# A change to a kernel

A Trainium2 kernel in Tile. Each change is traced through the code before it is run; then its result is given, and at the end why.

## The inputs

From the reference program:

~~~python
D_MODEL = 1024
BATCH = 1
SEQ = 2048
DEPTH = 1
CONV_CH = D_MODEL // 4
CONV_GROUPS = 4
CONV_WIDTH = 31
RET_VDIM = 64
RET_KDIM = RET_VDIM // 2
RET_HEADS = (3 * D_MODEL // 8) // RET_VDIM
RET_CHUNK = 128
ATT_HDIM = 64
ATT_HEADS = (3 * D_MODEL // 8) // ATT_HDIM
DILATED_BRANCHES = ((128, 1), (512, 4), (2048, 16))
ATT_BLOCK = 128
N_BUCKETS = 32
MAX_DISTANCE = 2048
D_FF = 4 * D_MODEL
EPS = 1e-6
ROPE_BASE = 10000.0
NEG_INF = -1e30
RET_W = RET_HEADS * RET_VDIM
ATT_W = ATT_HEADS * ATT_HDIM
MIX_W = CONV_CH + RET_W + ATT_W
IN_SIZES = (2 * CONV_CH, RET_HEADS * RET_KDIM, RET_HEADS * RET_KDIM, RET_W, RET_W, ATT_W, ATT_W, ATT_W)
IN_W = sum(IN_SIZES)
IN_SPLITS = [sum(IN_SIZES[:i + 1]) for i in range(len(IN_SIZES) - 1)]
kernel_name = "hybrid_conv_retention_dilated_attn"
F32 = jnp.float32
_drawn_inputs = setup_inputs
def setup_inputs(seed: int = 0) -> dict:
    key = jax.random.key(seed)
    ks = jax.random.split(key, 15)
    nrm = lambda k, shape: jax.random.normal(k, shape, F32)
    return {
        "x": nrm(ks[0], (BATCH, SEQ, D_MODEL)),
        "norm1_g": 1.0 + 0.02 * nrm(ks[1], (DEPTH, D_MODEL)),
        "w_in": nrm(ks[2], (DEPTH, D_MODEL, IN_W)) * D_MODEL ** -0.5,
        "conv_w": nrm(ks[3], (DEPTH, CONV_WIDTH, CONV_CH)) * CONV_WIDTH ** -0.5,
        "conv_b": 0.02 * nrm(ks[4], (DEPTH, CONV_CH)),
        "conv_g": 1.0 + 0.02 * nrm(ks[5], (DEPTH, CONV_CH)),
        "ret_g": 1.0 + 0.02 * nrm(ks[6], (DEPTH, RET_W)),
        "q_g": 1.0 + 0.02 * nrm(ks[7], (DEPTH, ATT_HDIM)),
        "k_g": 1.0 + 0.02 * nrm(ks[8], (DEPTH, ATT_HDIM)),
        "w_out": nrm(ks[9], (DEPTH, MIX_W, D_MODEL)) * MIX_W ** -0.5,
        "norm2_g": 1.0 + 0.02 * nrm(ks[10], (DEPTH, D_MODEL)),
        "w_ff1": nrm(ks[11], (DEPTH, D_MODEL, D_FF)) * D_MODEL ** -0.5,
        "w_ff2": nrm(ks[12], (DEPTH, D_FF, D_MODEL)) * D_FF ** -0.5,
        "rel_bias": 0.1 * nrm(ks[13], (N_BUCKETS, ATT_HEADS)),
    }
def setup_inputs(seed=0):
    import zlib
    import numpy as np
    out = dict(_drawn_inputs(seed))
    spreads = {}
    factors = {'norm1_g': 3.174,
     'conv_b': 19.315,
     'conv_g': 60.84,
     'ret_g': 7.328,
     'q_g': 8.0,
     'k_g': 8.0,
     'norm2_g': 10.65,
     'rel_bias': 23.417}
    for name, (base, spread) in spreads.items():
        noise = np.random.default_rng([zlib.crc32(name.encode()), seed]).standard_normal(out[name].shape)
        drawn = base * np.exp(spread * noise) if base else spread * noise
        out[name] = __import__('jax').numpy.asarray(drawn.astype(out[name].dtype))
    for name, factor in factors.items():
        out[name] = (out[name] * factor).astype(out[name].dtype)
    return out
~~~

## The kernel

This version passes the check below. Parts that the changes do not touch are left out, as marked.

~~~python
import math
from contextlib import ExitStack
import numpy as np
import concourse.bass as bass
from concourse import mybir
from concourse._compat import with_exitstack
F32 = mybir.dt.float32
F32R = mybir.dt.float32r
I32 = mybir.dt.int32
AF = mybir.ActivationFunctionType
ALU = mybir.AluOpType
AX = mybir.AxisListType
PSUM = bass.MemoryType.PSUM
DRAM = bass.MemoryType.DRAM
P = 128
D = 1024
KT = D // P
S = 2048
NT = S // P
FF = 4096
NF = FF // P
CONV = 256
TAPS = 31
HEADS = 6
W3 = 384
EPS = 1e-6
DILS = (1, 4, 16)
BIG = 1e30
TW = 384
HALF = 1024
GRP = 2
LEAD = 2
GAP = 2
WB = 8
LATER = 1000
CONV_A = (1, 0, 1, 0, 1)
CH = 512
@with_exitstack
def kernel_body(ctx, tc, x, xT, w_in, g1, g2, conv_w, conv_b, conv_g, ret_g, qk_g,
                             w_out, w_ff1, w_ff2, rel_bias, ident_c, bands_c, rope_c, decay_c,
                             causal_c, groups_c, outT):
    nc = tc.nc
    const = ctx.enter_context(tc.tile_pool(name="const", bufs=1))
    small = ctx.enter_context(tc.tile_pool(name="small", bufs=4))
    dram = ctx.enter_context(tc.tile_pool(name="dram", bufs=1, space=DRAM))
    qkT_d = [[dram.tile([P, 2, CH], F32, name=f"qkT_d{p}_{c}") for c in range(4)] for p in range(3)]
    v_d = dram.tile([S, W3], F32, name="v_d")
    o_d = [[dram.tile([S, 132], F32, name=f"o_d{b}_{p}") for p in range(3)] for b in range(3)]
    mix_d = [[dram.tile([P, HALF], F32, name=f"mix_d{k}_{h}") for h in range(2)] for k in range(KT)]
    band_d = dram.tile([HEADS * 3, P * TW], F32, name="band_d")
    def load_const(src, shape, name):
        t = const.tile(shape, F32, name=name)
        nc.sync.dma_start(out=t[:], in_=src)
        return t
    ident = load_const(ident_c, [P, P], "ident")
    ones = const.tile([P, 1], F32, name="ones")
    nc.vector.memset(ones[:], 1.0)
    g1t = load_const(g1, [P, KT], "g1t")
    g2t = load_const(g2, [P, KT], "g2t")
    rstd = const.tile([P, NT], F32, name="rstd")
    rhalf = const.tile([P, NT], F32, name="rhalf")
    power = const.tile([P, 1], F32, name="power")
    nc.vector.memset(power[:], -0.5)
    def rsqrt(y, x, n):
        nc.gpsimd.tensor_tensor(out=y, in0=x, in1=power[:].to_broadcast([P, n]), op=ALU.pow)
    def bc(ap, shape, axis):
        return ap.unsqueeze(axis).to_broadcast(shape)
    psA = ctx.enter_context(tc.tile_pool(name="psA", bufs=2, space=PSUM))
    consA = ctx.enter_context(tc.tile_pool(name="consA", bufs=1))
    stage = ctx.enter_context(tc.tile_pool(name="stage", bufs=3))
    proj = ExitStack()
    cv1 = proj.enter_context(tc.tile_pool(name="cv1", bufs=1))
    wp = proj.enter_context(tc.tile_pool(name="wp", bufs=48))
    hp = proj.enter_context(tc.tile_pool(name="hp", bufs=6))
    xp = proj.enter_context(tc.tile_pool(name="xp", bufs=2))
    first = ExitStack()
    rp = first.enter_context(tc.tile_pool(name="rp", bufs=2, side="right"))
    glu = ExitStack()
    cvw = glu.enter_context(tc.tile_pool(name="cvw", bufs=16, side="right"))
    cvp = glu.enter_context(tc.tile_pool(name="cvp", bufs=2, side="right"))
    def load_a(src, shape, name, pool=consA):
        t = pool.tile(shape, F32, name=name)
        nc.sync.dma_start(out=t[:], in_=src)
        return t
    def split_weights(c0, n, pool, tag):
        hi, lo = [], []
        for k0 in range(0, KT, 2):
            raw = stage.tile([P, 2, 512], F32, tag="raw", name=f"wraw{c0}_{k0}")
            nc.sync.dma_start(out=raw[:, :, :n],
                              in_=w_in[k0 * P:(k0 + 2) * P, c0:c0 + n].rearrange("(u p) c -> p u c", p=P))
            for u in range(2):
                k = k0 + u
                a = pool.tile([P, n], F32R, tag=tag, name=f"whi{c0}_{k}")
                b = pool.tile([P, n], F32R, tag=tag, name=f"wlo{c0}_{k}")
                nc.scalar.activation(out=a[:], in_=raw[:, u, :n], func=AF.Copy, scale=g1t[:, k:k + 1])
                nc.vector.scalar_tensor_tensor(out=b[:], in0=raw[:, u, :n], scalar=g1t[:, k:k + 1],
                                               in1=a[:].bitcast(F32), op0=ALU.mult, op1=ALU.subtract)
                hi.append(a)
                lo.append(b)
        return hi, lo
    xsrc = xT.rearrange("(k p) t -> p k t", p=P)
    def load_x(i):
        xs = xp.tile([P, KT, P], F32, tag="xs", name="xs")
        nc.sync.dma_start(out=xs[:], in_=xsrc[:, :, P * i:P * (i + 1)])
        return xs
    def load_xn(i):
        xn = cvp.tile([P, D], F32, tag="xn", name="xn", bufs=1)
        nc.sync.dma_start(out=xn[:], in_=x[i * P:(i + 1) * P, :])
        return xn
    def split_x(xs):
        hh = hp.tile([P, KT, P], F32R, tag="h", name="hh")
        hl = hp.tile([P, KT, P], F32R, tag="h", name="hl")
        nc.scalar.activation(out=hh[:], in_=xs[:], func=AF.Copy)
        nc.vector.tensor_tensor(out=hl[:], in0=xs[:], in1=hh[:].bitcast(F32), op=ALU.subtract)
        return hh, hl
    def gemm(ps, hs, ws):
        hh, hl = hs
        wh, wl = ws
        for k in range(KT):
            for m, (a, b) in enumerate(((hh, wh), (hh, wl), (hl, wh))):
                nc.tensor.matmul(ps, a[:, k, :], b[k][:], start=(k == 0 and m == 0), stop=(k == KT - 1 and m == 2))
    def bias_bands():
        rb = cv1.tile([33, HEADS], F32, name="rb")
        nc.vector.memset(rb[:], 1.0)
        nc.sync.dma_start(out=rb[0:32, :], in_=rel_bias)
        for b in range(3):
            bands = rp.tile([33, TW], F32, tag="rqk", name="bands")
            nc.sync.dma_start(out=bands[:], in_=bands_c[:, b, :])
            for h in range(HEADS):
                pb = psA.tile([P, 512], F32, tag="pt", name="pb")
                nc.tensor.matmul(pb[:, :TW], rb[:, h:h + 1].to_broadcast([33, P]), bands[:],
                                 start=True, stop=True)
                bt = rp.tile([P, TW], F32, tag="rtmp", name="bt")
# ... lines 134 to 137 left out
    def prefetch(i):
        hq[i] = split_x(x_first.pop(0) if x_first else load_x(i))
    w_conv = split_weights(0, 2 * CONV, cvw, "cw")
    xn_first = [load_xn(0)]
    x_first.append(load_x(1))
    xn_first.append(load_xn(1))
    w_ret = [split_weights(512 + g * W3, W3, wp, "w") for g in range(3)]
    bias_bands()
    cwt = load_a(conv_w, [P, 2, TAPS], "cwt", cv1)
    cbt = load_a(conv_b, [P, 2], "cbt", cv1)
    cgh = load_a(conv_g, [P, 2], "cgh", cv1)
    nc.vector.tensor_scalar(out=cgh[:], in0=cgh[:], scalar1=0.5, scalar2=None, op0=ALU.mult)
    grp = load_a(groups_c[:, 0:2], [P, 2], "grp", cv1)
    cbufs = []
# ... lines 152 to 159 left out
    st8 = consA.tile([P, 2, 64], F32, name="st8")
    nc.vector.memset(st8[:], 0.0)
    def conv_chunk(c):
        cbuf = cbufs[c]
        accs = [cv1.tile([P, CH], F32, tag=f"acc{j}", name=f"acc{j}")[:] for j in range(2)]
        for w in range(TAPS):
            for j in range(2):
                src = cbuf[:, j, w:w + CH]
                if w == 0:
                    nc.vector.tensor_scalar(out=accs[j], in0=src, scalar1=cwt[:, j, 0:1],
                                            scalar2=cbt[:, j:j + 1], op0=ALU.mult, op1=ALU.add)
                else:
                    nc.vector.scalar_tensor_tensor(out=accs[j], in0=src, scalar=cwt[:, j, w:w + 1],
                                                   in1=accs[j], op0=ALU.mult, op1=ALU.add)
            if w % 3 == 2:
                yield
        for _ in range(2):
            yield
        pm = psA.tile([P, 512], F32, tag="o", name="pm")
        for j in range(2):
            sq = cv1.tile([P, CH], F32, tag="tc", name="sqc")[:]
            nc.scalar.activation(out=sq, in_=accs[j], func=AF.Square)
            for q in range(4):
                nc.tensor.matmul(pm[:, (j * 4 + q) * 2:(j * 4 + q) * 2 + 2], sq[:, q * P:(q + 1) * P],
                                 grp[:], start=True, stop=True)
        ms = small.tile([P, 16], F32, tag="msc", name="msc", bufs=2)
        nc.vector.tensor_scalar(out=ms[:], in0=pm[:, 0:16], scalar1=EPS, scalar2=None, op0=ALU.add)
        rc = small.tile([P, 16], F32, tag="rc", name="rc", bufs=2)
        rsqrt(rc[:], ms[:], 16)
        for _ in range(2):
            yield
        for j in range(2):
            pr = psA.tile([P, 512], F32, tag="pt", name="pr")
            for q in range(4):
                for g in range(2):
                    cc = (j * 4 + q) * 2 + g
                    nc.tensor.matmul(pr[g * 64:(g + 1) * 64, q * P:(q + 1) * P],
                                     rc[:, cc:cc + 1].to_broadcast([P, 64]), ident[:],
                                     start=True, stop=True)
            hn = accs[j]
            nc.vector.scalar_tensor_tensor(out=hn, in0=accs[j], scalar=cgh[:, j:j + 1], in1=pr[:],
                                           op0=ALU.mult, op1=ALU.mult)
            th = cv1.tile([P, CH], F32, tag="tc", name="thc")[:]
# ... lines 203 to 205 left out
            nc.sync.dma_start(out=mix_d[j][c // 2][:, (c % 2) * CH:(c % 2 + 1) * CH], in_=th)
        yield
    def conv_part(i):
        hs = hq[i]
        xn = xn_first[i] if i < 2 else load_xn(i)
        ms = small.tile([P, 1], F32, tag="ms1", name="ms")
        nc.scalar.activation(out=xn[:], in_=xn[:], func=AF.Square, accum_out=ms[:])
        nc.vector.tensor_scalar(out=ms[:], in0=ms[:], scalar1=1.0 / D, scalar2=EPS, op0=ALU.mult, op1=ALU.add)
        rsqrt(rstd[:, i:i + 1], ms[:], 1)
        nc.vector.tensor_scalar(out=rhalf[:, i:i + 1], in0=rstd[:, i:i + 1], scalar1=0.5, scalar2=None,
                                op0=ALU.mult)
        ps = psA.tile([P, 512], F32, tag="mm", name="ps")
        gemm(ps[:], hs, w_conv)
        aa = cvp.tile([P, CONV], F32, tag="aa", name="aa")
        nc.scalar.activation(out=aa[:], in_=ps[:, 0:CONV], func=AF.Copy, scale=rhalf[:, i:i + 1])
        th = cvp.tile([P, CONV], F32, tag="th", name="th")
        nc.scalar.activation(out=th[:], in_=ps[:, CONV:2 * CONV], func=AF.Tanh, scale=rhalf[:, i:i + 1])
        nc.vector.scalar_tensor_tensor(out=aa[:], in0=th[:], scalar=1.0, in1=aa[:],
                                       op0=ALU.add, op1=ALU.mult)
        yield
        pt = psA.tile([P, 512], F32, tag="pt", name="ptc")
        for j in range(2):
            nc.tensor.transpose(pt[:, j * P:(j + 1) * P], aa[:, j * P:(j + 1) * P], ident[:])
        if i % 4 == 0:
            cbuf = cv1.tile([P, 2, TAPS - 1 + CH], F32, tag="cbuf", name="cbuf", bufs=2)
            if i == 0:
                nc.vector.memset(cbuf[:, :, 0:TAPS - 1], 0.0)
            else:
                nc.gpsimd.tensor_copy(out=cbuf[:, :, 0:TAPS - 1], in_=cbufs[-1][:, :, CH:CH + TAPS - 1])
            cbufs.append(cbuf)
        t0 = TAPS - 1 + (i % 4) * P
        nc.scalar.activation(out=cbufs[-1][:, :, t0:t0 + P],
                             in_=pt[:, 0:2 * P].rearrange("p (j t) -> p j t", j=2), func=AF.Copy)
        if i % 4 == 3:
            conv_work.append(conv_chunk(i // 4))
        yield
    def retain(i):
        hs = hq[i]
        rs = rstd[:, i:i + 1]
        rt = rp.tile([P, 2, 2, 32], F32, tag="rt", name="rt")
        nc.sync.dma_start(out=rt[:], in_=rope_c[i * P:(i + 1) * P])
        ps = psA.tile([P, 512], F32, tag="mm", name="ps")
        gemm(ps[:, :W3], hs, w_ret[0])
        raw = rp.tile([P, W3], F32, tag="raw", name="rraw", bufs=1)
        nc.scalar.activation(out=raw[:], in_=ps[:, :W3], func=AF.Copy, scale=rs)
        qk = rp.tile([P, W3], F32, tag="rqk", name="rqk")
        tmp = rp.tile([P, W3], F32, tag="rtmp", name="rtmp")
# ... lines 253 to 262 left out
        ps = psA.tile([P, 512], F32, tag="mm", name="ps")
        gemm(ps[:, :W3], hs, w_ret[1])
        vv = rp.tile([P, W3], F32, tag="rv", name="rv")
# ... lines 266 to 269 left out
        ps = psA.tile([P, 512], F32, tag="mm", name="ps")
        gemm(ps[:, :W3], hs, w_ret[2])
        sg = rp.tile([P, W3], F32, tag="rg", name="rg")
        th = rp.tile([P, W3], F32, tag="rtmp", name="rth")
# ... lines 274 to 278 left out
        pt = psA.tile([P, 512], F32, tag="pt", name="ptr")
# ... lines 280 to 282 left out
        kT = rp.tile([P, 2, P], F32, tag="rkT", name="rkT", bufs=1)
        nc.scalar.activation(out=kT[:, 0, :], in_=pt[:, P:2 * P], func=AF.Copy)
        nc.scalar.activation(out=kT[0:64, 1, :], in_=pt[0:64, 3 * P:4 * P], func=AF.Copy)
        qm = rp.tile([P, HEADS, P], F32, tag="rqm", name="rqm", bufs=1)
# ... lines 287 to 290 left out
        if i > 0:
            qT = rp.tile([P, 2, P], F32, tag="rqT", name="rqT", bufs=1)
# ... lines 293 to 295 left out
        sm = rp.tile([P, HEADS, P], F32, tag="rsm", name="rsm", bufs=1)
        for a, (h0, h1, n) in enumerate(((0, 4, P), (4, 6, 64))):
            sp = psA.tile([P, 512], F32, tag="s", name="rsp")
# ... lines 299 to 302 left out
        if i > 0:
            sd = rp.tile([P, HEADS, 64], F32, tag="rtmp", name="rsd")
# ... lines 305 to 309 left out
        po = psA.tile([P, 512], F32, tag="o", name="rpo")
# ... lines 311 to 316 left out
        if i < NT - 1:
            pk = psA.tile([P, 512], F32, tag="o", name="rpk")
# ... lines 319 to 323 left out
            for a in range(2):
# ... lines 325 to 327 left out
                nc.vector.tensor_scalar(out=st8[0:n, a, :], in0=st8[0:n, a, :], scalar1=decay[0:n, 3, a:a + 1],
                                        scalar2=None, op0=ALU.mult)
        sq = rp.tile([P, W3], F32, tag="rtmp", name="rsq")
        nc.scalar.activation(out=sq[:], in_=po[:, :W3], func=AF.Square)
        ss = small.tile([P, HEADS], F32, tag="rss", name="rss")
        nc.vector.tensor_reduce(out=ss[:], in_=sq[:].rearrange("p (h d) -> p h d", h=HEADS), axis=AX.X, op=ALU.add)
        nc.vector.tensor_tensor(out=ss[:], in0=ss[:], in1=decay[:, 2], op=ALU.mult)
        nc.vector.tensor_scalar(out=ss[:], in0=ss[:], scalar1=EPS, scalar2=None, op0=ALU.add)
        rr = small.tile([P, HEADS], F32, tag="rrr", name="rrr")
        rsqrt(rr[:], ss[:], HEADS)
        nc.vector.tensor_tensor(out=rr[:], in0=rr[:], in1=decay[:, 1], op=ALU.mult)
        ro = rp.tile([P, W3], F32, tag="ro", name="ro", bufs=1)
        nc.vector.tensor_tensor(out=ro[:].rearrange("p (h d) -> p h d", h=HEADS),
                                in0=po[:, :W3].rearrange("p (h d) -> p h d", h=HEADS),
                                in1=bc(rr[:], [P, HEADS, 64], 2), op=ALU.mult)
        nc.gpsimd.tensor_tensor(out=ro[:], in0=ro[:], in1=sg[:], op=ALU.mult)
        yield
        pt = psA.tile([P, 512], F32, tag="pt", name="ptr2")
        for p in range(3):
            nc.tensor.transpose(pt[:, p * P:(p + 1) * P], ro[:, p * P:(p + 1) * P], ident[:])
        rm = rp.tile([P, 3, P], F32, tag="rm", name="rm", bufs=1)
        nc.scalar.activation(out=rm[:], in_=pt[:, :W3].rearrange("p (a t) -> p a t", a=3), func=AF.Copy)
        t0 = (i % 8) * P
        for p in range(3):
            nc.sync.dma_start(out=mix_d[2 + p][i // 8][:, t0:t0 + P], in_=rm[:, p, :])
        yield
    conv_work = []
    def some_conv(n):
        at = tc.cur_priority
        tc.cur_priority = at + LATER
        while n and conv_work:
            if next(conv_work[0], "end") == "end":
                conv_work.pop(0)
            else:
                n -= 1
        tc.cur_priority = at
    conv_of = [conv_part(i) for i in range(NT)]
    ret_of = [retain(i) for i in range(NT)]
    def go(g, taps=0):
        next(g, None)
        some_conv(taps)
    prefetch(0)
# ... lines 370 to 398 left out
    def att_weights(g):
        w_att.append(split_weights(1664 + g * W3, W3, wp, "w"))
    prefetch(NT - 1)
    go(c1)
# ... lines 403 to 423 left out
    qkp = second.enter_context(tc.tile_pool(name="qkp", bufs=2, reuse_waits="tile"))
    def att_part(i):
        hs = hq[i]
        qk = []
        ss = small.tile([P, 2 * HEADS], F32, tag="ssq", name="ssq")
        for s in range(2):
            ps = psA.tile([P, 512], F32, tag="mm", name="ps")
            gemm(ps[:, :W3], hs, w_att[s])
            raw = qkp.tile([P, W3], F32, tag="raw", name="raw", bufs=4)
            nc.scalar.activation(out=raw[:], in_=ps[:, :W3], func=AF.Copy, scale=rstd[:, i:i + 1])
            sq = qkp.tile([P, W3], F32, tag="sqq", name="sqq")
            nc.scalar.activation(out=sq[:], in_=raw[:], func=AF.Square)
            nc.vector.tensor_reduce(out=ss[:, s * HEADS:(s + 1) * HEADS],
                                    in_=sq[:].rearrange("p (h d) -> p h d", h=HEADS), axis=AX.X, op=ALU.add)
            qk.append(raw)
            yield
        ms = small.tile([P, 12], F32, tag="ms12", name="ms12")
        nc.vector.tensor_scalar(out=ms[:], in0=ss[:], scalar1=1.0 / 64, scalar2=EPS,
                                op0=ALU.mult, op1=ALU.add)
        rq = small.tile([P, 12], F32, tag="rq", name="rq")
# ... lines 444 to 450 left out
        ps = psA.tile([P, 512], F32, tag="mm", name="ps")
        gemm(ps[:, :W3], hs, w_att[2])
        vt = qkp.tile([P, W3], F32, tag="vt", name="vt")
        nc.scalar.activation(out=vt[:], in_=ps[:, :W3], func=AF.Copy, scale=rstd[:, i:i + 1])
        nc.sync.dma_start(out=v_d[i * P:(i + 1) * P, :], in_=vt[:])
        yield
        for s in range(2):
            pt = psA.tile([P, 512], F32, tag="pt", name="ptq")
            for p in range(3):
                nc.tensor.transpose(pt[:, p * P:(p + 1) * P], qk[s][:, p * P:(p + 1) * P], ident[:])
            tt = qkp.tile([P, 3, P], F32, tag="tt", name="tt")
            nc.scalar.activation(out=tt[:], in_=pt[:, :W3].rearrange("p (a t) -> p a t", a=3), func=AF.Copy)
            for p in range(3):
                nc.sync.dma_start(out=qkT_d[p][i // 4][:, s, (i % 4) * P:(i % 4 + 1) * P], in_=tt[:, p, :])
        yield
    att_of = [att_part(i) for i in range(NT)]
    prefetch(0)
# ... lines 468 to 481 left out
    skp = stk.enter_context(tc.tile_pool(name="skp", bufs=1, side="right", reuse_waits="tile"))
    qs = [skp.tile([P, S], F32R, name=f"qs{h}") for h in range(2)]
    khi = [skp.tile([P, S], F32R, name=f"khi{h}") for h in range(2)]
    klo = [skp.tile([P, S], F32R, name=f"klo{h}") for h in range(2)]
    tabp = stk.enter_context(tc.tile_pool(name="tabp", bufs=1, side="right", reuse_waits="tile"))
    def band_table(p, b, full):
        w = 2 * P if full else P
        t = tabp.tile([P, 2, w], F32, tag=f"tab{b}", name="tab")
        for h in range(2):
            src = band_d[(2 * p + h) * 3 + b][127:127 + P * (TW - 1)].rearrange("(q w) -> q w", w=TW - 1)
            nc.sync.dma_start(out=t[:, h, :], in_=src[:, 2 * P - w:2 * P])
        return t
    def load_tables(p):
        return [band_table(p, b, b < 2) for b in range(3)]
    def build(p, c):
        cs = slice(c * CH, (c + 1) * CH)
        for h in range(2):
            raw = stage.tile([P, 2, CH], F32, tag="raw", name="qkraw")
            for u in range(2):
                nc.sync.dma_start(out=raw[u * 64:(u + 1) * 64], in_=qkT_d[p][c][h * 64:(h + 1) * 64])
            nc.scalar.activation(out=qs[h][:, cs], in_=raw[:, 0, :], func=AF.Copy)
            nc.scalar.activation(out=khi[h][:, cs], in_=raw[:, 1, :], func=AF.Copy)
            nc.gpsimd.tensor_tensor(out=qs[h][64:P, cs], in0=raw[64:P, 0, :], in1=qs[h][64:P, cs].bitcast(F32),
                                    op=ALU.subtract)
            nc.gpsimd.tensor_tensor(out=klo[h][:, cs], in0=raw[:, 1, :], in1=khi[h][:, cs].bitcast(F32),
                                    op=ALU.subtract)
# ... lines 508 to 524 left out
    lp = att.enter_context(tc.tile_pool(name="lp", bufs=4, side="right", reuse_waits="tile"))
    op = att.enter_context(tc.tile_pool(name="op", bufs=3, side="right", reuse_waits="tile"))
    cp = att.enter_context(tc.tile_pool(name="cp", bufs=2, side="right", reuse_waits="tile"))
    vp = att.enter_context(tc.tile_pool(name="vp", bufs=4, side="right", reuse_waits="tile"))
    actp = ctx.enter_context(tc.tile_pool(name="actp", bufs=16, reuse_waits="tile"))
    wcp = ctx.enter_context(tc.tile_pool(name="wcp", bufs=WB, reuse_waits="tile"))
    def split(src, pool, tag, shape):
        a = pool.tile(shape, F32R, tag=tag, name="hi_" + tag)
        b = pool.tile(shape, F32R, tag=tag, name="lo_" + tag)
        raw = stage.tile(shape, F32, tag="raw", name="rawc")
        nc.sync.dma_start(out=raw[:], in_=src)
        nc.scalar.activation(out=a[:], in_=raw[:], func=AF.Copy)
        nc.vector.tensor_tensor(out=b[:], in0=raw[:], in1=a[:].bitcast(F32), op=ALU.subtract)
        return a, b
    def load_mix(k, H):
        return split(mix_d[k][H][:], actp, "act", [P, HALF])
    def load_wout(d):
        return split(w_out[d], wcp, "w", [P, KT, P])
    turn = [0]
    def attend(tab, blocks, odst):
        orow = op.tile([P, 2, 132], F32, tag="orow", name="orow")
        w = tab.shape[2]
        one = all(len(v) == 1 for _, _, v in blocks)
        step = P if one else 256
        turn[0] += 1
        if one:
            sps = [psA.tile([P, 512], F32, tag=("s", "mm")[turn[0] % 2], name="sp")] * 2
            pts = [psA.tile([P, 512], F32, tag="pt", name="pt")] * 2
        else:
            sps = [psA.tile([P, 512], F32, tag=("s", "mm")[h], name="sp") for h in range(2)]
            pts = [psA.tile([P, 512], F32, tag="pt", name="pt") for _ in blocks]
        for h in range(2):
            sp = sps[h]
            o = h * 256 if one else 0
            for u, (qsl, ksl, vlist) in enumerate(blocks):
                c0, n = o + u * step, len(vlist) * P
                nc.tensor.matmul(sp[:, c0:c0 + n], qs[h][:, qsl], khi[h][:, ksl], start=True, stop=False)
                nc.tensor.matmul(sp[:, c0:c0 + n], qs[h][:, qsl], klo[h][:, ksl], start=False, stop=True)
        for h in range(2):
            sp = sps[h]
            o = h * 256 if one else 0
            for u, (qsl, ksl, vlist) in enumerate(blocks):
                nk = len(vlist)
                c0, n = o + u * step, nk * P
                lt = lp.tile([P, 256], F32, tag="lt", name="lt", bufs=8)
                nc.vector.tensor_tensor_reduce(out=lt[:, :n], in0=sp[:, c0:c0 + n], in1=tab[:, h, w - n:w],
                                               scale=1.0, scalar=3.0e38, op0=ALU.add, op1=ALU.min,
                                               accum_out=orow[:, u, 128 + h:129 + h])
                nc.scalar.activation(out=lt[:, :n], in_=lt[:, :n], func=AF.Exp, scale=-1.0,
                                     bias=orow[:, u, 128 + h:129 + h], accum_out=orow[:, u, 130 + h:131 + h])
                for c in range(nk):
                    q = (u * 2 + h) if one else h * nk + c
                    nc.tensor.transpose(pts[u][:, q * P:(q + 1) * P], lt[:, c * P:(c + 1) * P], ident[:])
        po = psA.tile([P, 512], F32, tag="o", name="po")
        for u, (qsl, ksl, vlist) in enumerate(blocks):
            nk = len(vlist)
            if u == 0 or not one:
                st = lp.tile([P, 512], F32, tag="st", name="st")
                n = 512 if one else 2 * nk * P
                if turn[0] % 2 == 0 if one else u == 0:
                    nc.scalar.activation(out=st[:, :n], in_=pts[u][:, :n], func=AF.Copy)
                else:
                    nc.vector.tensor_copy(out=st[:, :n], in_=pts[u][:, :n])
            for h in range(2):
                for c in range(nk):
                    q = (u * 2 + h) if one else h * nk + c
                    nc.tensor.matmul(po[:, u * P + h * 64:u * P + (h + 1) * 64], st[:, q * P:(q + 1) * P],
                                     vlist[c][:, h * 64:(h + 1) * 64], start=(c == 0), stop=(c == nk - 1))
        pv = po[:, 0:2 * P].rearrange("p (u c) -> p u c", u=2)
        if one:
            nc.vector.tensor_copy(out=orow[:, :, 0:P], in_=pv)
        else:
            nc.scalar.activation(out=orow[:, :, 0:P], in_=pv, func=AF.Copy)
        nc.sync.dma_start(out=odst, in_=orow[:])
    def combine(p, g):
        ot = cp.tile([P, 4, 3, 132], F32, tag="ot", name="ot", bufs=1)
        for b in range(3):
            nc.sync.dma_start(out=ot[:, :, b, :],
                              in_=o_d[b][p][g * CH:(g + 1) * CH, :].rearrange("(n k) c -> k n c", k=P))
        yield
        nm = ot[:, :, :, 128:130]
        mn = small.tile([P, 4, 2], F32, tag="mn", name="mn")
        nc.vector.tensor_reduce(out=mn[:], in_=nm.rearrange("p n b h -> p n h b"), axis=AX.X, op=ALU.min)
        e = small.tile([P, 4, 3, 2], F32, tag="e", name="e")
        for b in range(3):
            nc.vector.tensor_tensor(out=e[:, :, b, :], in0=mn[:], in1=nm[:, :, b, :], op=ALU.subtract)
        nc.scalar.activation(out=e[:], in_=e[:], func=AF.Exp)
        se = small.tile([P, 4, 3, 2], F32, tag="se", name="se")
        for b in range(3):
            nc.vector.tensor_tensor(out=se[:, :, b, :], in0=e[:, :, b, :], in1=ot[:, :, b, 130:132], op=ALU.mult)
        den = small.tile([P, 4, 2], F32, tag="den", name="den")
        nc.vector.tensor_reduce(out=den[:], in_=se[:].rearrange("p n b h -> p n h b"), axis=AX.X, op=ALU.add)
        nc.vector.reciprocal(out=den[:], in_=den[:])
        for b in range(3):
            nc.vector.tensor_tensor(out=e[:, :, b, :], in0=e[:, :, b, :], in1=den[:], op=ALU.mult)
        for n in range(4):
            ov = ot[:, n, :, 0:P].rearrange("p b (h d) -> p b h d", h=2)
            nc.vector.tensor_tensor(out=ov, in0=ov, in1=bc(e[:, n], [P, 3, 2, 64], 3), op=ALU.mult)
        mt = cp.tile([P, 4, P], F32, tag="mt", name="mt", bufs=1)
        nc.gpsimd.tensor_tensor(out=mt[:], in0=ot[:, :, 0, 0:P], in1=ot[:, :, 1, 0:P], op=ALU.add)
        nc.gpsimd.tensor_tensor(out=mt[:], in0=mt[:], in1=ot[:, :, 2, 0:P], op=ALU.add)
        yield
        pt = psA.tile([P, 512], F32, tag="o", name="ptm")
        for n in range(4):
            nc.tensor.transpose(pt[:, n * P:(n + 1) * P], mt[:, n, :], ident[:])
        mo = cp.tile([P, 512], F32, tag="mo", name="mo", bufs=1)
        nc.scalar.activation(out=mo[:], in_=pt[:], func=AF.Copy)
        nc.sync.dma_start(out=mix_d[5 + p][g // 2][:, (g % 2) * 512:(g % 2 + 1) * 512], in_=mo[:])
    todo = []
    def tick():
        for x in todo:
            x[0] -= 1
        due = [x for x in todo if x[0] <= 0]
        todo[:] = [x for x in todo if x[0] > 0]
        for x in due:
            x[1]()
    def add_combine(delay, p, g):
        c = combine(p, g)
        for n in range(3):
            todo.append([delay + n * GAP, lambda: next(c, None)])
    def attention(p):
        pc = slice(p * P, (p + 1) * P)
        tab1, tab4, tab16 = load_tables(p) if p else tabs
        v16 = v_d[:, pc].rearrange("(k r) c -> k r c", r=16)
        o16 = o_d[2][p].rearrange("(k r) c -> k r c", r=16)
        v4 = v_d[:, pc].rearrange("(m k r) c -> r k m c", k=P, r=4)
        o4 = o_d[1][p].rearrange("(m k r) c -> r k m c", k=P, r=4)
        v1 = v_d[:, pc].rearrange("(n k) c -> k n c", k=P)
        o1 = o_d[0][p].rearrange("(n k) c -> k n c", k=P)
        v16t = [None]
        def branch16(r0):
            if r0 % 4 == 0:
                v16t[0] = vp.tile([P, 4, P], F32, tag="v", name="v16")
                nc.sync.dma_start(out=v16t[0][:], in_=v16[:, r0:r0 + 4, :])
            blocks = []
            for r in (r0, r0 + 1):
                sl = slice(r, r + 16 * P - 15, 16)
                blocks.append((sl, sl, [v16t[0][:, r % 4, :]]))
            attend(tab16, blocks, o16[:, r0:r0 + 2, :])
        def branch4(half, r):
            m0 = 2 * half
            lo0 = max(m0 - 1, 0)
            vt = vp.tile([P, 4, P], F32, tag="v", name="v4")
            nc.sync.dma_start(out=vt[:, :m0 + 2 - lo0, :], in_=v4[r][:, lo0:m0 + 2, :])
            blocks = []
            for m in (m0, m0 + 1):
                lo = max(m - 1, 0)
                q0 = 512 * m + r
                blocks.append((slice(q0, q0 + 4 * P - 3, 4), slice(512 * lo + r, q0 + 4 * P - 3, 4),
                               [vt[:, mm - lo0, :] for mm in range(lo, m + 1)]))
            attend(tab4, blocks, o4[r][:, m0:m0 + 2, :])
        def branch1(n):
            n0 = max(n - 1, 0)
            vt = vp.tile([P, 4, P], F32, tag="v", name="v1")
            nc.sync.dma_start(out=vt[:, :n + 2 - n0, :], in_=v1[:, n0:n + 2, :])
            blocks = []
            for nn in (n, n + 1):
                lo = max(nn - 1, 0)
                blocks.append((slice(nn * P, (nn + 1) * P), slice(lo * P, (nn + 1) * P),
                               [vt[:, m - n0, :] for m in range(lo, nn + 1)]))
            attend(tab1, blocks, o1[:, n:n + 2, :])
        if p:
            todo.append([1, lambda: build(p, 2)])
            todo.append([4, lambda: build(p, 3)])
        else:
            build(0, 3)
        for r in range(4):
            branch4(0, r)
            tick()
        for n in range(0, 8, 2):
            branch1(n)
            tick()
        for r0 in range(0, 16, 2):
            branch16(r0)
            tick()
        add_combine(2, p, 0)
        add_combine(4, p, 1)
        if p < 2:
            todo.append([3, lambda: build(p + 1, 0)])
        for r in range(4):
            branch4(1, r)
            tick()
        for n in range(8, 16, 2):
            branch1(n)
            if p < 2 and n == 10:
                build(p + 1, 1)
            if n == 10:
                add_combine(2, p, 2)
            tick()
        add_combine(2, p, 3)
    mix0, wout0 = [], []
    def ahead(k, d):
        at = tc.cur_priority
        tc.cur_priority = at + LATER
        if k is not None:
            mix0.append(load_mix(k, 0))
        if d is not None:
            wout0.append(load_wout(d))
        tc.cur_priority = at
    for p in range(3):
        if p == 2:
            for k in range(7):
                todo.append([8 + 2 * k, lambda k=k: ahead(k, None)])
            todo.append([21, lambda: ahead(None, 0)])
            todo.append([23, lambda: ahead(None, 1)])
            todo.append([25, lambda: ahead(7, 2)])
        attention(p)
    while todo:
        tick()
    att.close()
    stk.close()
    x1p = ctx.enter_context(tc.tile_pool(name="x1p", bufs=8, side="right", reuse_waits="tile"))
    tp = ctx.enter_context(tc.tile_pool(name="tp", bufs=2, side="right", reuse_waits="tile"))
    hidp = ctx.enter_context(tc.tile_pool(name="hidp", bufs=8, side="right", reuse_waits="tile"))
    wxp = ctx.enter_context(tc.tile_pool(name="wxp", bufs=2, side="right", reuse_waits="tile"))
    turn = [0]
    def bank(name):
        turn[0] += 1
        return psA.tile([P, CH], F32, tag=("mm", "s", "pt", "o")[turn[0] % 4], name=name)
    def mm3(ps, w, wsel, act, csel, first, last):
        for m, (a, b) in enumerate(((0, 0), (0, 1), (1, 0))):
            nc.tensor.matmul(ps, w[a][wsel], act[b][csel], start=(first and m == 0), stop=(last and m == 2))
    for H in range(2):
        mix = mix0 if H == 0 else [load_mix(k, H) for k in range(KT)]
        x1, h2 = [], []
        ssum = [tp.tile([P, CH], F32, tag="ssum", name=f"ssum{c}") for c in range(2)]
        for d in range(KT):
            wo = wout0[d] if H == 0 and d < len(wout0) else load_wout(d)
            xt = x1p.tile([P, HALF], F32, tag="x1", name=f"x1_{d}")
            nc.sync.dma_start(out=xt[:], in_=xT[d * P:(d + 1) * P, H * HALF:(H + 1) * HALF])
            for c in range(2):
                cs = slice(c * CH, (c + 1) * CH)
                ps = bank("psc")
                for k in range(KT):
                    mm3(ps[:], wo, (slice(None), k, slice(None)), mix[k], (slice(None), cs), k == 0, k == KT - 1)
                nc.vector.tensor_tensor(out=xt[:, cs], in0=xt[:, cs], in1=ps[:], op=ALU.add)
                if d == 0:
                    nc.scalar.activation(out=ssum[c][:], in_=xt[:, cs], func=AF.Square)
                else:
                    sq = tp.tile([P, CH], F32, tag="sq", name="sq2")
                    nc.scalar.activation(out=sq[:], in_=xt[:, cs], func=AF.Square)
                    nc.gpsimd.tensor_tensor(out=ssum[c][:], in0=ssum[c][:], in1=sq[:], op=ALU.add)
            x1.append(xt)
        for k in range(KT):
            hh = actp.tile([P, HALF], F32R, tag="act", name=f"h2h{k}")
            hl = actp.tile([P, HALF], F32R, tag="act", name=f"h2l{k}")
            nc.scalar.activation(out=hh[:], in_=x1[k][:], func=AF.Copy, scale=g2t[:, k:k + 1])
            nc.vector.scalar_tensor_tensor(out=hl[:], in0=x1[k][:], scalar=g2t[:, k:k + 1],
                                           in1=hh[:].bitcast(F32), op0=ALU.mult, op1=ALU.subtract)
            h2.append((hh, hl))
        rb = tp.tile([P, HALF], F32, tag="rb", name="rb", bufs=1)
        for c in range(2):
            pm = bank("pm2")
            for q in range(4):
                nc.tensor.matmul(pm[:, q:q + 1], ssum[c][:, q * P:(q + 1) * P], ones[:], start=True, stop=True)
            ms = small.tile([P, 4], F32, tag="ms4", name="ms4")
            nc.vector.tensor_scalar(out=ms[:], in0=pm[:, 0:4], scalar1=1.0 / D, scalar2=EPS,
                                    op0=ALU.mult, op1=ALU.add)
            r2 = small.tile([P, 4], F32, tag="r2", name="r2")
            rsqrt(r2[:], ms[:], 4)
            pr = bank("pr2")
            for q in range(4):
                nc.tensor.matmul(pr[:, q * P:(q + 1) * P], r2[:, q:q + 1].to_broadcast([P, P]), ident[:],
                                 start=True, stop=True)
            nc.scalar.activation(out=rb[:, c * CH:(c + 1) * CH], in_=pr[:], func=AF.Copy)
        def ff1(g):
            hid, w2 = [], []
            for f in range(g * GRP, (g + 1) * GRP):
                w1 = split(w_ff1[f], wxp if f % GRP == 0 else wcp, "w", [P, KT, P])
                hh = hidp.tile([P, HALF], F32R, tag="hid", name="hidh")
                hl = hidp.tile([P, HALF], F32R, tag="hid", name="hidl")
                for c in range(2):
                    cs = slice(c * CH, (c + 1) * CH)
                    ps = bank("psf")
                    for k in range(KT):
                        mm3(ps[:], w1, (slice(None), k, slice(None)), h2[k], (slice(None), cs), k == 0, k == KT - 1)
                    r = tp.tile([P, CH], F32, tag="r", name="r")
                    nc.vector.scalar_tensor_tensor(out=r[:], in0=ps[:], scalar=0.0, in1=rb[:, cs],
# ... lines 803 to 805 left out
                    nc.vector.tensor_tensor(out=hl[:, cs], in0=r[:], in1=hh[:, cs].bitcast(F32), op=ALU.subtract)
                hid.append((hh, hl))
                w2.append(split(w_ff2[f * P:(f + 1) * P, :], wcp, "w", [P, D]))
            return hid, w2
        def ff2(g, hid, w2):
            for d in range(KT):
                for c in range(2):
                    cs = slice(c * CH, (c + 1) * CH)
                    ps = bank("pso")
                    for u in range(GRP):
                        mm3(ps[:], w2[u], (slice(None), slice(d * P, (d + 1) * P)), hid[u], (slice(None), cs),
                            u == 0, u == GRP - 1)
                    nc.vector.tensor_tensor(out=x1[d][:, cs], in0=x1[d][:, cs], in1=ps[:], op=ALU.add)
                if g == NF // GRP - 1:
                    nc.sync.dma_start(out=outT[d * P:(d + 1) * P, H * HALF:(H + 1) * HALF], in_=x1[d][:])
        ahead = ff1(0)
        for g in range(NF // GRP):
            cur = ahead
            if g + 1 < NF // GRP:
                ahead = ff1(g + 1)
            ff2(g, *cur)
def _shape_constants():
    ident = np.eye(P, dtype=np.float32)
    bands = np.zeros((33, 3, TW), np.float32)
    c = np.arange(TW)
    dist = 255 - c
    valid = (dist >= 0) & (dist <= P)
    for b, dil in enumerate(DILS):
        n = np.clip(dist, 0, P) * dil
        nf = np.maximum(n, 1).astype(np.float32)
# ... lines 836 to 840 left out
    inv = (1.0 / (np.float32(10000.0) ** np.linspace(0, 1, 16, dtype=np.float32))).astype(np.float32)
    ang = (np.arange(S, dtype=np.float32)[:, None] * inv[None, :]).astype(np.float64)
    cos, sin = np.repeat(np.cos(ang), 2, axis=1), np.repeat(np.sin(ang), 2, axis=1)
    sin[:, 0::2] *= -1.0
    ks = 32.0 ** -0.5
    rope = np.stack([np.stack([cos, cos * ks], 1), np.stack([sin, sin * ks], 1)], 1).astype(np.float32)
    lg = np.log(1.0 - 2.0 ** (-5.0 - np.arange(HEADS)))
    j = np.arange(P)[:, None] + 1.0
    decay = np.zeros((P, 4, HEADS), np.float32)
    decay[:, 0] = np.exp(-lg * j)
# ... lines 851 to 860 left out
    groups[64:, 1] = 1.0 / 64
    return ident, bands, rope, decay, causal, groups
def _layout(x, norm1_g, w_in, conv_w, conv_b, conv_g, ret_g, q_g, k_g, w_out, norm2_g, w_ff1, w_ff2, rel_bias):
    a = {}
# ... lines 865 to 871 left out
    a["conv_g"] = conv_g[0].reshape(2, P).T
    a["ret_g"] = np.broadcast_to(ret_g[0][None], (P, W3))
    a["qk_g"] = np.broadcast_to(np.stack([q_g[0], k_g[0]])[:, None], (2, P, 64))
    a["w_out"] = w_out[0].reshape(KT, P, KT, P).transpose(2, 1, 0, 3)
    a["w_ff1"] = w_ff1[0].reshape(KT, P, NF, P).transpose(2, 1, 0, 3)
    a["w_ff2"] = w_ff2[0]
    a["rel_bias"] = rel_bias
    for name, v in zip(("ident_c", "bands_c", "rope_c", "decay_c", "causal_c", "groups_c"), _shape_constants()):
        a[name] = v
    return {k: np.ascontiguousarray(v) for k, v in a.items()}
def kernel(**inputs):
    import concourse.bacc as bacc
# ... lines 884 to 887 left out
    args = [nc.dram_tensor(n, v.shape, mybir.dt.from_np(v.dtype), kind="ExternalInput").ap()
            for n, v in arrays.items()]
    out = nc.dram_tensor("outT", (D, S), F32, kind="ExternalOutput").ap()
    with tile.TileContext(nc, schedule_with_timeline_sim=True) as tc:
        kernel_body(tc, *args, out)
    r = run_bass_kernel_spmd(nc, [arrays], core_ids=[0])
    return np.ascontiguousarray(r.results[0]["outT"].T)[None]
~~~

## The check

Each version is built for the chip and then run in the instruction-level simulator with its race detector on. The run must end, and the outputs must be finite and agree with the reference within bounds. A version can fail by a data race, a semaphore race, a deadlock, NaN or inf, wrong values, a read of memory that it has not written, or a refusal by the build. The simulator fills memory that was never written with NaN and refuses most reads of bytes that still belong to an earlier tile. Tile gives a tile its slot at its first write; tiles of one tag take their slots in the order in which the code first writes them, while other ready work may be reordered; a deadlock over slots is found when the kernel is built.

## Change 1, to the kernel above

~~~diff
--- before.py
+++ after.py
@@ -31,6 +31,7 @@
 GRP = 2
 LEAD = 2
 GAP = 2
+AHEAD = 2
 WB = 8
 LATER = 1000
 CONV_A = (1, 0, 1, 0, 1)
@@ -547,12 +548,12 @@
         one = all(len(v) == 1 for _, _, v in blocks)
         step = P if one else 256
         turn[0] += 1
+        par = turn[0] % 2
+        lts = {}
         if one:
-            sps = [psA.tile([P, 512], F32, tag=("s", "mm")[turn[0] % 2], name="sp")] * 2
-            pts = [psA.tile([P, 512], F32, tag="pt", name="pt")] * 2
+            sps = [psA.tile([P, 512], F32, tag=("s", "mm")[par], name="sp")] * 2
         else:
             sps = [psA.tile([P, 512], F32, tag=("s", "mm")[h], name="sp") for h in range(2)]
-            pts = [psA.tile([P, 512], F32, tag="pt", name="pt") for _ in blocks]
         for h in range(2):
             sp = sps[h]
             o = h * 256 if one else 0
@@ -572,23 +573,37 @@
                                                accum_out=orow[:, u, 128 + h:129 + h])
                 nc.scalar.activation(out=lt[:, :n], in_=lt[:, :n], func=AF.Exp, scale=-1.0,
                                      bias=orow[:, u, 128 + h:129 + h], accum_out=orow[:, u, 130 + h:131 + h])
+                lts[h, u] = lt
+        yield
+        if one:
+            pts = [psA.tile([P, 512], F32, tag="pt", name="pt")] * 2
+        else:
+            pts = [psA.tile([P, 512], F32, tag="pt", name="pt") for _ in blocks]
+        for u, (qsl, ksl, vlist) in enumerate(blocks):
+            nk = len(vlist)
+            for h in range(2):
                 for c in range(nk):
                     q = (u * 2 + h) if one else h * nk + c
-                    nc.tensor.transpose(pts[u][:, q * P:(q + 1) * P], lt[:, c * P:(c + 1) * P], ident[:])
-        po = psA.tile([P, 512], F32, tag="o", name="po")
+                    nc.tensor.transpose(pts[u][:, q * P:(q + 1) * P], lts[h, u][:, c * P:(c + 1) * P], ident[:])
+        sts = []
         for u, (qsl, ksl, vlist) in enumerate(blocks):
             nk = len(vlist)
             if u == 0 or not one:
                 st = lp.tile([P, 512], F32, tag="st", name="st")
                 n = 512 if one else 2 * nk * P
-                if turn[0] % 2 == 0 if one else u == 0:
+                if par if one else u == 0:
                     nc.scalar.activation(out=st[:, :n], in_=pts[u][:, :n], func=AF.Copy)
                 else:
                     nc.vector.tensor_copy(out=st[:, :n], in_=pts[u][:, :n])
+            sts.append(st)
+        yield
+        po = psA.tile([P, 512], F32, tag="o", name="po")
+        for u, (qsl, ksl, vlist) in enumerate(blocks):
+            nk = len(vlist)
             for h in range(2):
                 for c in range(nk):
                     q = (u * 2 + h) if one else h * nk + c
-                    nc.tensor.matmul(po[:, u * P + h * 64:u * P + (h + 1) * 64], st[:, q * P:(q + 1) * P],
+                    nc.tensor.matmul(po[:, u * P + h * 64:u * P + (h + 1) * 64], sts[u][:, q * P:(q + 1) * P],
                                      vlist[c][:, h * 64:(h + 1) * 64], start=(c == 0), stop=(c == nk - 1))
         pv = po[:, 0:2 * P].rearrange("p (u c) -> p u c", u=2)
         if one:
@@ -596,6 +611,7 @@
         else:
             nc.scalar.activation(out=orow[:, :, 0:P], in_=pv, func=AF.Copy)
         nc.sync.dma_start(out=odst, in_=orow[:])
+        yield
     def combine(p, g):
         ot = cp.tile([P, 4, 3, 132], F32, tag="ot", name="ot", bufs=1)
         for b in range(3):
@@ -641,7 +657,17 @@
     def add_combine(delay, p, g):
         c = combine(p, g)
         for n in range(3):
-            todo.append([delay + n * GAP, lambda: next(c, None)])
+            todo.append([delay + AHEAD + n * GAP, lambda: next(c, None)])
+    flight = []
+    def unit(u):
+        head = flight.pop(0) if u is None or len(flight) == AHEAD else None
+        if head:
+            next(head)
+        if u:
+            next(u)
+            flight.append(u)
+        if head:
+            next(head)
     def attention(p):
         pc = slice(p * P, (p + 1) * P)
         tab1, tab4, tab16 = load_tables(p) if p else tabs
@@ -660,7 +686,7 @@
             for r in (r0, r0 + 1):
                 sl = slice(r, r + 16 * P - 15, 16)
                 blocks.append((sl, sl, [v16t[0][:, r % 4, :]]))
-            attend(tab16, blocks, o16[:, r0:r0 + 2, :])
+            return attend(tab16, blocks, o16[:, r0:r0 + 2, :])
         def branch4(half, r):
             m0 = 2 * half
             lo0 = max(m0 - 1, 0)
@@ -672,7 +698,7 @@
                 q0 = 512 * m + r
                 blocks.append((slice(q0, q0 + 4 * P - 3, 4), slice(512 * lo + r, q0 + 4 * P - 3, 4),
                                [vt[:, mm - lo0, :] for mm in range(lo, m + 1)]))
-            attend(tab4, blocks, o4[r][:, m0:m0 + 2, :])
+            return attend(tab4, blocks, o4[r][:, m0:m0 + 2, :])
         def branch1(n):
             n0 = max(n - 1, 0)
             vt = vp.tile([P, 4, P], F32, tag="v", name="v1")
@@ -682,30 +708,30 @@
                 lo = max(nn - 1, 0)
                 blocks.append((slice(nn * P, (nn + 1) * P), slice(lo * P, (nn + 1) * P),
                                [vt[:, m - n0, :] for m in range(lo, nn + 1)]))
-            attend(tab1, blocks, o1[:, n:n + 2, :])
+            return attend(tab1, blocks, o1[:, n:n + 2, :])
         if p:
             todo.append([1, lambda: build(p, 2)])
             todo.append([4, lambda: build(p, 3)])
         else:
             build(0, 3)
         for r in range(4):
-            branch4(0, r)
+            unit(branch4(0, r))
             tick()
         for n in range(0, 8, 2):
-            branch1(n)
+            unit(branch1(n))
             tick()
         for r0 in range(0, 16, 2):
-            branch16(r0)
+            unit(branch16(r0))
             tick()
         add_combine(2, p, 0)
         add_combine(4, p, 1)
         if p < 2:
             todo.append([3, lambda: build(p + 1, 0)])
         for r in range(4):
-            branch4(1, r)
+            unit(branch4(1, r))
             tick()
         for n in range(8, 16, 2):
-            branch1(n)
+            unit(branch1(n))
             if p < 2 and n == 10:
                 build(p + 1, 1)
             if n == 10:
@@ -727,9 +753,11 @@
                 todo.append([8 + 2 * k, lambda k=k: ahead(k, None)])
             todo.append([21, lambda: ahead(None, 0)])
             todo.append([23, lambda: ahead(None, 1)])
-            todo.append([25, lambda: ahead(7, 2)])
+            todo.append([28, lambda: ahead(7, 2)])
         attention(p)
-    while todo:
+    while flight or todo:
+        if flight:
+            unit(None)
         tick()
     att.close()
     stk.close()
~~~

### Trace

**Step 1. Hunks in order.**
- `AHEAD = 2`: a new module constant.
- `attend`, head: adds `par` and `lts`. The `pts` tiles (PSUM tag "pt") leave this place.
- Softmax loop: `lts[h, u] = lt`, then the first `yield`. `pts` is made after it, and the transposes run u outer, h inner.
- Copy loop: fills `sts` from tag "st"; the ACT/DVE choice for `one` units is flipped. Second `yield`.
- `po` (PSUM tag "o") and the PV matmuls read `sts[u]`. A last `yield` follows the store of `orow`.
- `add_combine`: every delay grows by `AHEAD`.
- `flight` and `unit`: a queue of two units.
- Branches return the generator, and the callers wrap them in `unit(...)`.
- `ahead(7, 2)` moves from 25 to 28, and the drain becomes `while flight or todo`.

**Step 2. Does every generator run to its end?**
Call the units U0, U1, U2.
- U0: `flight` is empty, so head is None; `next(U0)` runs phase 1. U1 does the same.
- U2: `len(flight) == AHEAD`, so U0 is popped. U0 runs phase 2, U2 runs phase 1, U0 runs phase 3 and stops at the third `yield`.

Each unit gets exactly three `next` calls, and the last `yield` prevents StopIteration. With `unit(None)` the head gets phases 2 and 3 back to back. After `attention(2)` two units remain, and the first two drain trips finish them before `att.close()`.

**Step 3. Are late-bound names safe?**
`turn[0] += 1` runs at the first `next`, and `par` is local to the generator, so a later unit cannot change it. `turn = [0]` is rebound only after the drain. `vlist` is built eagerly in the branch, so replacing `v16t[0]` does not alter an older unit. `ahead = ff1(0)` is also rebound after the drain.

**Step 4. PSUM indices and values.**
- For `one`, q = 2u+h covers 0..3 of a shared "pt" tile, and `st[:, :512]` copies all of it. At u=1 no new `st` is made, but `sts.append(st)` appends the same tile, so `sts[1]` exists.
- Otherwise, with nk=1 (m=0 or n=0), q is 0..1 and n=256; with nk=2, q is 0..3 and n=512. Every copied column has been written by a transpose.

The flipped parity picks another engine for the same copy. ACT and DVE may both read PSUM, and the output is fp32 in SBUF.

**Step 5. Slots while two units wait.**
- "orow", `bufs=3`: first written in phase 1 by `accum_out`, last read by the phase 3 store. At U2's phase 1, U0, U1 and U2 are live: three. U3 reuses U0's slot, and U0's store was emitted in `unit(U2)`.
- "lt", `bufs=8`: four per unit. U0's transposes come before U2's phase 1, so U1 and U2 hold eight. This is exactly enough in code order, where `next(head)` precedes `next(u)`.
- "st", `bufs=4`: at most two per unit, all used between the head's phases 2 and 3.
- "v", `bufs=4`: the branch call loads U2's v before U0's phase 3, giving three live. Branch16 pairs share a tile and need fewer.
- "pt", `bufs=2`: two per unit, read in the same phase. "s" and "mm" are read only in phase 1. "o": `po` and combine's `ptm` are each allocated and read within one phase.

Every wait for a slot points at an instruction emitted earlier, so no cycle forms. No tile size or `bufs` grows.

**Step 6. Could `build` or `load_tables` overwrite what a waiting unit needs?**
In a unit, `qs`, `khi`, `klo` and `tab` are read only by the score matmuls and `tensor_tensor_reduce`, all in phase 1, which is emitted at the same place as the old call. `build(p + 1, 0)` falls after `branch4(1, 2)`; the remaining `branch4(1, 3)` starts at column 512*1+3. `build(p + 1, 1)` follows `branch1(10)`, and `branch1(12)` starts at 11*128=1408. `load_tables(p + 1)` comes after every phase 1 of p.

**Step 7. Does combine load `o_d` rows before they are stored?**
Let T be the tick count after branch16; `flight` holds r0=12 and 14.
- g=0: first step at T+4. The stores of 12 and 14 are emitted in the units of T+1 and T+2.
- g=1: T+6.
- g=2 is added before tick T+6 with `branch1(8)` and `branch1(10)` in flight, so its first step is at T+9. Their stores come with units 12 and 14, at T+7 and T+8. Rows 1024..1535 are complete.
- g=3 is added after T+8, first step T+12. Units 12 and 14 are stored at T+9 and T+10, by the next attention or by `unit(None)`.

Each load follows its stores in the code, so the dependency through DRAM runs the right way.

**Step 8. Single-slot tiles of combine.**
Steps: g0 at T+4, 6, 8; g1 at T+6, 8, 10; g2 at T+9, 11, 13; g3 at T+12, 14, 16. At T+6 g0's read of "ot" precedes g1's load, since g0 is earlier in `todo`. At T+8 g0's transposes of "mt" precede g1's write. g2 takes "ot" at T+9 after g1's T+8, and "mt" at T+11 after T+10. g3 takes "ot" at T+12 and "mt" at T+14, after g2's T+11 and T+13. The next p begins its combines 24 ticks later. No inversion.

**Step 9. Prefetch of the mix in p=2.**
T is 16. `mix_d[7][0]` is written by g0 at tick 24 and g1 at tick 26; `ahead(7, 2)` is at 28. The old 25 would have read too early, and the moved constant closes that. k=6 loads at tick 20, while p=1's g1 ended at its T+10, which is tick 2 of p=2. k=5 is earlier still. `mix0` receives 0..7 in order and `wout0` 0, 1, 2. "act" holds 16 of 16 and "w" holds 6 of 8.

**Step 10. Accumulation groups in a bank.**
In `po` the matmuls of each (u, h) go start to stop before the next group. `start` clears bits over the bank's written quadrants but not data, as the Trainium skill's "PSUM — Partial Sum Buffer" page states, so finished groups keep their sums. The same page has matmuls start and complete in program order. The split places no other unit's group in the same `po`: each unit makes its own `po` in phase 3, and the scores go to "s" and "mm" tiles.

**Step 11. `orow` between its two writers.**
Columns 128..131 are written in phase 1 for both u and h; columns 0..127 in phase 3, on DVE or ACT. The store follows both and reads fully written bytes.

**Step 12. Weighing.**
No fault was found. The riskiest new access is combine's load of `o_d` rows whose stores are now two units late; `delay + AHEAD + n * GAP` closes it, and the 28 closes the matching read of `mix_d[7][0]`. The tightest slots are "lt" at 8 of 8 and "orow" at 3 of 3; in code order every wait for them points at an instruction emitted earlier. The forecast is that this version passes.

Verdict before the run: it passes the check (chance of passing: 93 in 100).

### Result

The version passed the check.

## Why change 1 passed

A near version produced NaN or inf:

~~~text
NonfiniteError: mix_d7_0_99 has 65536 nan elements, 50%
~~~

From that version to this one:

~~~diff
--- before.py
+++ after.py
@@ -754,11 +754,9 @@
             todo.append([21, lambda: ahead(None, 0)])
             todo.append([23, lambda: ahead(None, 1)])
-            todo.append([25, lambda: ahead(7, 2)])
+            todo.append([28, lambda: ahead(7, 2)])
         attention(p)
     while flight or todo:
         if flight:
             unit(None)
-        tick()
-    while todo:
         tick()
     att.close()
~~~

The place most easily broken is the early read of `mix_d[7][0]` in p=2. `load_mix(7, 0)` reads all 1024 columns, which two combines store: g=0 the first 512 and g=1 the rest. With `delay + AHEAD + n * GAP` and 16 ticks before `add_combine(2, p, 0)`, g=0 fires at ticks 20, 22, 24 and g=1 at 22, 24, 26. `todo.append([28, lambda: ahead(7, 2)])` issues the load after both stores, so Tile sees a read after writes.

The near version kept 25. At that tick g=0 has stored at 24 and g=1 has not. The message agrees: `mix_d7_0_99 has 65536 nan elements, 50%`, and 128 by 512 is 65536 of 131072. Its extra `while todo:` loop is inert, since `while flight or todo` already empties the list.

The rule, from the code and the stated simulator behavior, is that a dependency covers only writes issued earlier in the code; unwritten DRAM reads as NaN. The other risks close by order. In code order, with `next(head)` before `next(u)`, "lt" counts 8 of 8 slots, and each wait for one points at an instruction emitted earlier. The `o_d` loads start at T+4, T+6, T+9 and T+12, while the last stores they need come by T+2, T+2, T+8 and T+10. The chip was not run.

The trace in hindsight. The forecast was right. Step 9 decided it: g=0 stores at tick 24, g=1 at 26, the load moved to 28, and "The old 25 would have read too early". The near version's half-NaN tile confirms that count. Steps 5, 7 and 8 recount correctly: three "orow" slots, eight "lt" slots, and the combine ticks T+4, 6, 8; T+6, 8, 10; T+9, 11, 13; T+12, 14, 16. The pass settles, for the simulator, the slot order, the late stores and the drain. No step rests on left-out lines for its verdict.

To carry over. When a change delays producers held in a tick queue, recount the tick of every store against each later read queued with its own fixed delay, for every part of the tile that the read covers.
